# A change to a kernel

A Trainium2 kernel in raw Bass. Each change is traced through the code before it is run; then its result is given, and at the end why.

## The inputs

From the reference program:

~~~python
D_MODEL = 2048
BATCH = 1
SEQ = 256
DEPTH = 2
MIX_WIDTH = D_MODEL
A_HEAD_DIM = 64
A_WIDTH = 3 * D_MODEL // 8
A_Q_HEADS = A_WIDTH // A_HEAD_DIM
A_KV_HEADS = A_Q_HEADS // 3
A_GROUP = A_Q_HEADS // A_KV_HEADS
A_KV_WIDTH = A_KV_HEADS * A_HEAD_DIM
WINDOW = 128
ATTN_BLOCK = 128
ROPE_THETA = 500000.0
ROT_DIM = A_HEAD_DIM // 4
B_WIDTH = D_MODEL // 4
B_CONV_WIDTH = 31
C_HEAD_DIM = 128
C_HEADS = (MIX_WIDTH - A_WIDTH - B_WIDTH) // C_HEAD_DIM
C_WIDTH = C_HEADS * C_HEAD_DIM
C_CONV_WIDTH = 4
CHUNK = 64
EPS = 1e-6
MAX_POS_OFFSET = 4096
COL_SPLITS = (A_WIDTH, A_KV_WIDTH, A_KV_WIDTH, A_WIDTH,
              2 * B_WIDTH, B_WIDTH,
              3 * C_WIDTH, C_HEADS, C_HEADS, C_WIDTH)
IN_COLS = sum(COL_SPLITS)
HEAD_V = 128
N_HEADS_TOTAL = D_MODEL // HEAD_V
DIFF_HEADS = N_HEADS_TOTAL // 2
GLA_HEADS = N_HEADS_TOTAL // 4
RET_HEADS = N_HEADS_TOTAL - DIFF_HEADS - GLA_HEADS
DIFF_QK = HEAD_V // 2
GLA_DK = HEAD_V // 2
GLA_DV = HEAD_V
GLA_TAU = 16.0
def setup_inputs(seed=0):
    out = dict(first_inputs(seed))
    for name, value in second_inputs(seed + 1).items():
        if name != "x":
            out[name + "_2"] = value
    return out
def setup_inputs(seed=0):
    import zlib
    import numpy as np
    out = dict(_drawn_inputs(seed))
    spreads = {}
    factors = {'q_norm_w': 8.0,
     'k_norm_w': 8.0,
     'sinks': 18.779,
     'b_conv_b': 3.23,
     'b_ln_w': 6.011,
     'b_ln_b': 6.714,
     'b_pw_b': 3.665,
     'c_onorm_w': 3.172,
     'gla_gate_b_2': 4.125,
     'head_gain_2': 3.266,
     'ln2_g_2': 3.252,
     'conv_b_2': 3.287,
     'final_g_2': 8.457}
    for name, (base, spread) in spreads.items():
        noise = np.random.default_rng([zlib.crc32(name.encode()), seed]).standard_normal(out[name].shape)
        drawn = base * np.exp(spread * noise) if base else spread * noise
        out[name] = __import__('jax').numpy.asarray(drawn.astype(out[name].dtype))
    for name, factor in factors.items():
        out[name] = (out[name] * factor).astype(out[name].dtype)
    return out
~~~

## The kernel

This version passes the check below. Parts that the changes do not touch are left out, as marked.

~~~python
from contextlib import ExitStack
import math
import numpy as np
import concourse.bass as bass
from concourse import mybir
F32 = mybir.dt.float32
F32R = mybir.dt.float32r
I32 = mybir.dt.int32
ACT = mybir.ActivationFunctionType
ALU = mybir.AluOpType
AX = mybir.AxisListType
MUL, ADD, SUB, MAX, MIN, GE = ALU.mult, ALU.add, ALU.subtract, ALU.max, ALU.min, ALU.is_ge
D, T, IN1, IN2, DFF = 2048, 256, 6668, 6176, 5632
NEG = -1.0e30
LEVELS = (1, 2, 4, 8, 16, 32, 64)
NRAW, NW = 3, 4
KP = 2
def shape_constants():
    f = np.float32
    j = np.arange(128)[:, None]
    i = np.arange(128)[None, :]
    c1 = [np.eye(128), (j <= i) * 1.0, np.where(i >= j, 0.0, NEG)]
# ... lines 23 to 44 left out
    cos = np.tile(np.cos(ang.astype(np.float64)), (4, 1))
    sin = np.tile(np.sin(ang.astype(np.float64)), (4, 1))
# ... lines 47 to 62 left out
    def __init__(self, sem, names):
        self.sem, self.names = sem, names
        self.place = {n: i + 1 for i, n in enumerate(names)}
        self.count = 0
        assert len(self.place) == len(names)
    def __call__(self, name):
        assert self.names[self.count] == name, (name, self.names[self.count])
        self.count += 1
        return self.sem, 1
    def at(self, name):
        return self.sem, self.place[name]
class Count:
    def __init__(self, sem):
        self.sem = sem
    def __call__(self):
        return self.sem, 1
    def at(self, n):
        return self.sem, n + 1
class Chunk:
    def __init__(self, index, phase, l, name, width, kp, tiles):
        self.index, self.phase, self.l, self.name = index, phase, l, name
        self.width, self.kp, self.tiles = width, kp, tiles
        self.end = tiles[-1][0]
class Engine:
    def __init__(self):
        self.evacs, self.gens, self.flags = [], [], set()
    def pump(self):
        for lst in (self.evacs, self.gens):
            for g in list(lst):
                if next(g, "end") == "end":
                    lst.remove(g)
    def until(self, *names):
        while not self.flags.issuperset(names):
            yield
def walk(e, chunks):
    def product(ch):
        for n in range(len(ch.tiles)):
            need = e.needs(ch, n)
            while need not in e.flags:
                e.pump()
            e.tile(ch, n)
            if ch.phase in ("1o", "2o") and ch.name == 3 and n in (2, 4, 6):
                e.flags.add(f"free{n // 2 - 1}")
            if n < len(ch.tiles) - 1:
                e.pump()
# ... lines 108 to 121 left out
    def enter(r):
        e.flags.intersection_update({f"{n}{c}" for n in ("free", f"h{r}") for c in range(4)} | {"prm", "set up"})
# ... lines 124 to 180 left out
MERGED = {"1o": [k for _, t in MERGE1 for k in t], "2o": [k for _, t in MERGE2 for k in t]}
ROUND = {"1o": 0, "2o": 2}
def plan_of(a):
    plan, chunks = [], {}
    def add(phase, l, name, mat, segs, kts, row0=0, order=None):
        width = sum(s[1] for s in segs)
        kp = kts if kts * width <= KP * 512 else KP
        tiles = []
        for k in order or range(0, kts, kp):
            tiles.append((len(plan), k))
            plan.append((mat, segs, width, row0 + k, kp))
        chunks[phase, l, name] = Chunk(len(chunks), phase, l, name, width, kp, tiles)
# ... lines 193 to 210 left out
def program(nc, a, out):
    with ExitStack() as ctx:
        def sb(name, shape, dt=F32):
            return ctx.enter_context(nc.sbuf_tensor(name, shape, dt))
        def sem(name):
            return ctx.enter_context(nc.semaphore(name))
        def steps(name, names):
            return Steps(sem(name), names)
        def count(name):
            return Count(sem(name))
        T, A, V, G, Y = nc.tensor, nc.scalar, nc.vector, nc.gpsimd, nc.sync
        X = sb("X", [128, 2, D])
        Ah = sb("Ah", [128, 16, 256], F32R)
        Al = sb("Al", [128, 16, 256], F32R)
        RAW = sb("RAW", [128, NRAW, KP * 512])
        WH = sb("WH", [128, NW, KP * 512], F32R)
        WL = sb("WL", [128, NW, KP * 512], F32R)
        GT = sb("GT", [128, 16, 256])
        AR = sb("AR", [128, 16896])
        SM = sb("SM", [128, 768])
        with nc.sbuf_tensor("Zh", [128, 8, 256], F32R) as Zh, nc.sbuf_tensor("Zl", [128, 8, 256], F32R) as Zl:
            pass
        ZA = sb("ZA", [128, 4096])
        ONES = sb("ONES", [128, 128])
        C1 = sb("C1", [128, 1544])
        PRM = sb("PRM", [128, 1258])
        PB = sb("PB", [128, 864])
        PS = ctx.enter_context(nc.psum_tensor("PS", [128, 8, 512], F32))
        scr = nc.dram_tensor("bias_scratch", [8, 128, 512], F32, kind="Internal")
        lt_scr = nc.dram_tensor("lt_scratch", [48, 32, 32], F32, kind="Internal")
        base_scr = nc.dram_tensor("base_scratch", [48, 32, 32], F32, kind="Internal")
        ident = C1[:, 0:128]
        UINC = C1[:, 128:256]
        MINC = C1[:, 256:384]
        MS = [C1[:, 384 + 128 * n:512 + 128 * n] for n in range(7)]
        MATT = C1[:, 1280:1536]
        MCAU = C1[:, 1408:1536]
        INVF = C1[:, 1536:1544]
        EPS = SM[:, 766:767]
        def ar(o, *shape, of=AR):
            n = int(np.prod(shape))
            v = of[:, o:o + n]
            if len(shape) == 2:
                v = v.rearrange("p (a b) -> p a b", b=shape[1])
            elif len(shape) == 3:
                v = v.rearrange("p (a b c) -> p a b c", b=shape[1], c=shape[2])
            return v
        def za(o, *shape):
            return ar(o, *shape, of=ZA)
        def flat(v):
            return v.rearrange("p a b -> p (a b)")
        def two(v):
            return v.rearrange("p (a b) -> p a b", b=256)
        def by128(v):
            return v.rearrange("p (a b) -> p a b", b=128)
        def bank(b, n=512):
            return PS[:, b, 0:n]
        def prow(s):
            return PS[:, 2 * s:2 * s + 2, :].rearrange("p b n -> p (b n)")
        def ptile(s, c):
            return PS[:, 2 * s + c // 2, 256 * (c % 2):256 * (c % 2) + 256]
        plan, chunks = plan_of(a)
        in_order = sorted(chunks.values(), key=lambda ch: ch.index)
        def raw_view(j):
            n = plan[j][4] * plan[j][2]
            return RAW[:, j % NRAW, 0:n] if plan[j][4] == KP else SM[:, 240:240 + n]
# ... lines 277 to 296 left out
        LL = range(2)
        R4, R3, R2 = range(4), range(3), range(2)
# ... lines 299 to 303 left out
        def per_layer(names):
            return [f"{l}.{n}" for l in LL for n in names]
# ... lines 306 to 361 left out
        for i in range(len(items) + 3):
# ... lines 363 to 366 left out
            if 0 <= i - 1 < 12:
                ad += [f"{n}{i - 1}" for n in ("rs", "rc", "nm")]
            if 0 <= i - 2 < 12:
                ap += [f"tr{i - 2}"]
                aa_ += [f"tc{i - 2}"]
            if 0 <= i - 3 < 12:
                ap += [f"pv{i - 3}"]
                ad += [f"gt{i - 3}"]
        ad += ["gate0", "gate1"]
        a_act, a_pe, a_dve = steps("a_act", per_layer(aa_)), steps("a_pe", per_layer(ap)), steps("a_dve", per_layer(ad))
        fa, fp, fd = [], [], []
        for name, _ in C2CH:
            if name in ("gv", "rv", "dv0", "dv1"):
                fa += [name + ".0", name + ".1"]
            elif name != "ga":
                fa += [name + ".sc0", name + ".sc1"]
                fp += [name + ".tr"]
                fa += [name + ".q", name + ".k"] if name == "gqk" else [name + (".th" if name in ("gr", "rg") else ".cp")]
                fd += [name + ".g"] if name in ("gr", "rg") else []
        s_act, s_pe, s_dve = steps("leave2_act", per_layer(fa)), steps("leave2_pe", per_layer(fp)), steps("leave2_dve", per_layer(fd))
        lev_pe, lev_act, lev_dve = [], [], []
        for i in range(26):
            for d in R2:
                n, k = divmod(i - d, 3)
                if 0 <= n < 8:
                    lev_pe += [f"cs{d}{n}"] if k == 0 else [f"sc{d}{n}x", f"sc{d}{n}"] if k == 2 else []
                    lev_act += [f"ex{d}{n}"] if k == 1 else []
            for d in (1, 0):
                n, k = divmod(i - d, 3)
                lev_dve += [f"pa{d}{n - 1}"] if k == 0 and 1 <= n < 9 else [f"qk{d}{n}"] if k == 1 and 0 <= n < 8 else []
        ga_ = ["le", "za", "ze", "zl", "zi"] + lev_act
        gd = ["l0", "l1", "l2", "l3", "l4", "l5", "one", "gatc", "zu", "zc", "zd", "zn", "zm", "zp", "zs", "la", "at0", "at"] + lev_dve
        gp = ["gat", "z0", "z1", "dgx", "dg"] + lev_pe + ["go0", "go1", "gm0", "gm1"]
        ga_ += ["gh0", "gs0", "gh1", "gs1", "gl0", "gr0", "gl1", "gr1"]
        gd += ["gn0", "gg00", "gg01", "gn1", "gg10", "gg11"]
        g_act, g_pe, g_dve = steps("gla_act", per_layer(ga_)), steps("gla_pe", per_layer(gp)), steps("gla_dve", per_layer(gd))
        PLACES = 44
        PVAT = [8 * p + (16, 16, 16, 14)[p] for p in R4]
        OMAT = [8 * p + (20, 20, 20, 16)[p] for p in R4]
        ONAT = [8 * p + (23, 23, 23, 18)[p] for p in R4]
        da, dp, dd = [], [], []
        for t in range(PLACES):
            h, k = divmod(t, 4)
            dp += [f"tr{h - 2}"] if k == 0 and 2 <= h < 10 else []
            dp += [f"s{h}x", f"s{h}"] if k == 0 and h < 8 else []
            dp += [f"{n}{p}" for p in R4 for n, at in (("pv", PVAT[p]), ("om", OMAT[p])) if t == at]
            da += [f"ex{h}{k - 2}{i}" for i in R2] if h < 8 and k in (2, 3) else []
            da += [f"pt{h - 2}"] if k == 1 and 2 <= h < 10 else []
            da += [n + str(p) for p in R4 for two_, at in ((("oh", "os"), PVAT[p] + 1), (("ol", "or"), OMAT[p] + 1)) if t == at for n in two_]
            dd += [f"{n}" for p in R4 if t == ONAT[p] for n in (f"on{p}", f"og{p}0", f"og{p}1")]
            dd += [f"{n}{h}{k - 1}" for n in ("sb", "mx", "mn")] if h < 8 and k in (1, 2) else []
            dd += [f"{n}{h - 1}{k // 3}" for n in ("rc", "rl", "pa", "pb")] if k in (0, 3) and 1 <= h < 9 else []
        d_act, d_pe, d_dve = steps("diff_act", per_layer(da)), steps("diff_pe", per_layer(dp)), steps("diff_dve", per_layer(dd))
        ra = ["zab", "zexp", "ul"] + [f"e{k}{h}" for h in R4 for k in (1, 2)]
        rp = ["rot0", "rot1"]
        rd = ["z", "u", "c0", "c1", "ur", "cm", "cp", "sp", "lg"] + [f"{n}{h}" for h in R4 for n in ("ge", "le", "ad")]
        rd += [f"{n}{g}" for g in R2 for n in ("sn", "co", "ro")]
        for g in R2:
            rp += [f"sc{g}0", f"sc{g}1", f"ov{g}", f"om{g}"]
            rd += [f"ct{g}{e}{j}" for e in R2 for j in R2] + [f"on{g}", f"og{g}0", f"og{g}1"]
            ra += [f"{n}{g}" for n in ("oh", "os", "ol", "or")]
        r_act, r_pe, r_dve = steps("ret_act", per_layer(ra)), steps("ret_pe", per_layer(rp)), steps("ret_dve", per_layer(rd))
        ups = range(22)
        f_act = steps("up_act", [f"{l}.{c}.{n}" for l in LL for c in ups for n in ("sc0", "sc1", "ct0", "ct1", "ct2", "ct3", "th", "hi")])
        f_pe = steps("up_pe", [f"{l}.{c}.tr" for l in LL for c in ups])
        f_dve = steps("up_dve", [f"{l}.{c}.{n}" for l in LL for c in ups
                                 for n in ("a0", "a1", "a2", "a3", "b0", "b1", "b2", "b3", "th", "zz", "lo")])
        QW, KW, SK, ALG, DTB, LAMP, RDL = [], [], [], [], [], [], []
        rowloads = []
        def row(lst, src, n):
            o = sum(r[2] for r in rowloads)
            rowloads.append((o, src, n))
            lst.append(PB[:, o:o + n])
        for l in LL:
            row(QW, a["q_norm_w"][l], 64)
        for l in LL:
            row(KW, a["k_norm_w"][l], 64)
        for l in LL:
            row(SK, a["sinks"][l], 12)
        for l in LL:
            row(ALG, a["c_a_log"][l], 6)
        for l in LL:
            row(DTB, a["c_dt_bias"][l], 6)
        for l in LL:
            row(LAMP, a["diff_lambda_2"][l].rearrange("a b -> (a b)"), 256)
        for l in LL:
            row(RDL, a["ret_decay_logit_2"][l].rearrange("a b -> (a b)"), 8)
        ROPE = PB[:, 832:864]
        SINT, COST = ROPE[:, 0:16], ROPE[:, 16:32]
        POS = SM[:, 760:762]
        col, prm_rows = {}, []
        def add_rows(key, src2d):
            col[key] = sum(r.shape[0] for r in prm_rows)
            prm_rows.append(src2d)
        def chan(v):
            return v.rearrange("(c p) -> c p", p=128)
        for l in LL:
            add_rows(("norm", l), chan(a["norm_w"][l]))
            add_rows(("bcw", l), a["b_conv_w"][l].rearrange("k (c p) -> (k c) p", p=128))
            add_rows(("bcb", l), chan(a["b_conv_b"][l]))
            add_rows(("blw", l), chan(a["b_ln_w"][l]))
            add_rows(("blb", l), chan(a["b_ln_b"][l]))
            add_rows(("bpb", l), chan(a["b_pw_b"][l]))
# ... lines 470 to 478 left out
        STAGE = 10752
        def P(key, c=0, n=1):
            return PRM[:, col[key] + c:col[key] + c + n]
        GAIN = [("norm", 0), ("norm", 1), ("ln1", 0), ("ln2", 0), ("ln1", 1), ("ln2", 1)]
        JUNK, NARROW = ar(12288, 512), ar(10240, 256)
        SS = SM[:, 64:72].rearrange("p (t c) -> p t c", t=2)
        RSTD = SM[:, 72:74]
        HOT, RB = AR[0:32, 4096:4608], AR[0:32, 4608:4616]
        BIASROW = [AR[:, 5120 + 512 * h:5632 + 512 * h] for h in range(8)]
        lam0 = [0.8 - 0.6 * math.exp(-0.3 * l) for l in LL]
        Q = ar(0, 18, 256)
        TM, UU = ar(0, 12, 128), ar(1536, 12, 128)
        DT, LT, RV = ar(4608, 12, 128), ar(6144, 12, 128), ar(6144, 12, 128)
        XT, LX = ar(7680, 6, 128), ar(8448, 6, 128)
        KB, AA, TTM = ar(9216, 6, 256), ar(9216, 12, 128), ar(10752, 12, 128)
        NS2 = [ar(9216 + 1024 * i, 1024) for i in (0, 1, 0)]
        NS = [NS2[r // 2][:, 512 * o:512 * o + 512] for r, o in enumerate((0, 1, 1, 0, 0, 1))]
        NB = (4, 5, 6, 5, 4, 5)
        QK, QT, SQT = ar(12288, 2, 1024), ar(14336, 10, 256), ar(14336, 2, 1024)
        PW = ar(4608, 4, 512)
        RT = [ar(16384 + 128 * i, 128).rearrange("p (h d) -> p h d", d=8) for i in R4]
        SBUFS = [ar(12288 + 512 * i, 512) for i in R4]
        OA = ar(0, 6, 256)
        OB = [ar(9216, 512), ar(0, 512)]
        OSQ = [ar(9728, 512), ar(512, 512)]
        TMP, TMF, ACC, HB, TB = za(0, 2, 512), za(0, 1024), za(1024, 4, 256), za(2048, 4, 256), za(2048, 4, 256)
        VV = za(3584, 2, 256)
        LOWER = SM[:, 560:688]
        BASE, BTMP = ZA[0:48, 3072:4096].rearrange("p (c i) -> p c i", i=32), SM[0:48, 272:528]
        BA = SM[:, 80:104].rearrange("p (t n) -> p t n", t=2)
        def tn(o):
            return SM[:, o:o + 12].rearrange("p (t n) -> p t n", t=2)
        BETA, Z, GG, GC = tn(104), tn(116), tn(128), tn(184)
        Zf, Gf, Ef, Uf, Cf = [SM[:, o:o + 12] for o in (116, 128, 140, 152, 164)]
        NEA, XG = SM[:, 176:182], SM[:, 196:202]
        KSS = SM[:, 208:240]
        AM = [SM[:, 240 + 8 * i:242 + 8 * i] for i in R4]
        AES = [SM[:, 242 + 8 * i:244 + 8 * i] for i in R4]
        ARS = [SM[:, 244 + 8 * i:246 + 8 * i] for i in R4]
# ... lines 518 to 520 left out
        RQK, RVV, GV = za(1024, 4, 256), za(2048, 2, 512), za(3072, 2, 512)
        DQ, DV, GQ, GK = ar(0, 8, 256), ar(2048, 2, 1024), ar(4096, 2, 256), ar(4608, 2, 256)
        LA, EE, QKE, GQK = ar(5120, 2, 2, 256), ar(6144, 2, 512), [ar(7168 + 1024 * d, 2, 512) for d in R2], ar(4096, 2, 512)
        SPZ = [ar(6144 + 1024 * k, 1024) for k in R4]
        AT, W2, MB, BI = ar(9216, 4, 2, 256), ar(11264, 2304), ar(13568, 896), ar(4096, 8, 384)
        GA = SM[:, 0:64].rearrange("p (t n) -> p t n", t=2)
        GAT, GW = ar(14464, 2, 256), ar(14976, 2, 256)
        GO, GSQ = [ar(14464 + 1024 * g, 512) for g in R2], [ar(14976 + 1024 * g, 512) for g in R2]
        LM, NL = SM[:, 106:108], SM[:, 104:105]
        DD, E1, E2 = ar(11264, 4, 384), ar(12800, 384), ar(13184, 384)
        R0, RP, RN = ar(13568, 384), ar(13952, 384), ar(14336, 384)
        CO, SI, RO = ar(14720, 256), ar(14976, 256), ar(15232, 128)
        CT, TP, RO_, RSQ = ar(15360, 2, 512), ar(15360, 2, 512), ar(16384, 512), ar(12800, 512)
        LG, RZ, RE, RU, RC = [SM[:, 112 + 8 * i:120 + 8 * i] for i in range(5)]
        SC = [ar(7168 + 2048 * i, 2, 512) for i in R2]
        PT = [ar(8192 + 2048 * i, 2, 512) for i in R2]
        MX = [[SM[:, 160 + 16 * i + 8 * q:162 + 16 * i + 8 * q] for q in R2] for i in R2]
        RS = [[SM[:, 164 + 16 * i + 8 * q:166 + 16 * i + 8 * q] for q in R2] for i in R2]
        CV = [ar(6144, 4, 256), ar(7168, 4, 256)]
        TH = [ar(8192, 2, 256), ar(8704, 2, 256)]
        UT = [ar(9216, 2, 512), ar(10240, 2, 512)]
        FG, XN = ar(4096, D), ar(0, 2, D)
        def head(b, e):
            return PS[:, b, 128 * e:128 * e + 128]
        def pair_of(g, p):
            return 2 * g + p // 2, p % 2
        def x_at(ch):
            return x_added.at(sum(1 for o in in_order if o.index < ch.index and o.phase in ("1o", "2o", "dn")))
# ... lines 549 to 567 left out
        def merged_at(tag, l, k):
            return 8 * (ROUND[tag] + l) + MERGED[tag].index(k)
        ROUND_OF = {"1": lambda l: l, "2": lambda l: 2 + 2 * l, "up": lambda l: 3 + 2 * l}
        FIRST = {"1": C1CH[0][0], "2": C2CH[0][0], "up": 0}
        def needs(ch, n):
            k = ch.tiles[n][1]
            if FIRST.get(ch.phase, None) == ch.name:
                return f"h{ROUND_OF[ch.phase](ch.l)}{k // 4}"
            return f"m{k}" if ch.phase in ("1o", "2o") and ch.name == 0 else ""
        def round_of(ch):
            return ROUND_OF[ch.phase](ch.l)
        last_h = {0: ("1", 0, C1CH[-1][0]), 1: ("1", 1, C1CH[-1][0]), 2: ("2", 0, C2CH[-1][0]), 4: ("2", 1, C2CH[-1][0]),
                  3: ("up", 0, 21), 5: ("up", 1, 21)}
        before = {1: chunks["1o", 0, 3], 2: chunks["1o", 1, 3], 3: chunks["2o", 0, 3], 4: chunks["up", 0, 21], 5: chunks["2o", 1, 3]}
        prm_parts, at = [[], []], 0
# ... lines 583 to 592 left out
        def gt_index(r, c, q):
            return 8 * r + 2 * c + q
        def pe_program():
            e = Engine()
            def tr(o, i, n=128):
                return T.transpose(o, i, ident[0:n, 0:n])
            def mm(o, lhs, rhs, start=True, stop=True):
                return T.matmul(o, lhs, rhs, start=start, stop=stop, skip_group_check=True)
# ... lines 601 to 633 left out
            def add_x(ch):
                pass
            def boot():
                T.wait_ge(ident_in, 16)
            def turn_x(c, q, b):
                for k in R2:
                    for t in R2:
                        o = 512 * c + 256 * q + 128 * k
                        ins = tr(PS[:, b, 256 * k + 128 * t:256 * k + 128 * t + 128], X[:, t, o:o + 128])
                ins.then_inc(*p_tr())
# ... lines 644 to 703 left out
            def leave_narrow(ch, n):
                s, key = ch.index % 2, f"{ch.phase}.{ch.l}"
                yield
                T.wait_ge(*n_act.at(key + ".copy"))
                for k in R2:
                    ins = tr(PS[:, 2 * s + k, 256:256 + n], NARROW[0:n, 128 * k:128 * k + 128], n)
                ins.then_inc(*n_pe(key))
                yield
                e.flags.add(ch.name)
            def leave_first(ch):
                if ch.name == "ba":
                    return (yield from leave_narrow(ch, 12))
                if ch.name in ("qa0", "qa1"):
                    e.flags.add(ch.name)
                    return
                if ch.name == "va":
                    e.flags.add("va")
                yield from leave_turn(ch, e_act, e_pe, "va.z" if ch.name == "va" else ch.name)
            def leave_second(ch):
                if ch.name == "ga":
                    return (yield from leave_narrow(ch, 32))
                if ch.name in ("gv", "rv", "dv0", "dv1"):
                    e.flags.add(ch.name)
                    return
                yield from leave_turn(ch, s_act, s_pe, ch.name)
            def merged(tag, l):
                for name, tiles in MERGE1 if tag == "1o" else MERGE2:
                    yield from e.until(name)
                    e.flags.update(f"m{k}" for k in tiles)
                    yield
                e.flags.add("merged")
            def mixer_b(l):
                def m(s):
                    return f"{l}.{s}"
# ... lines 738 to 772 left out
                def m(s):
                    return f"{l}.{s}"
# ... lines 775 to 917 left out
            def mixer_a(l):
                def m(s):
                    return f"{l}.{s}"
# ... lines 921 to 945 left out
                for i in range(15):
                    if i == 3:
                        yield from e.until("va")
                    if i < 12:
                        t, h0 = items[i]
                        W = 128 + 128 * t
# ... lines 952 to 963 left out
                    if 0 <= i - 2 < 12:
                        t, h0 = items[i - 2]
                        W = 128 + 128 * t
# ... lines 967 to 974 left out
                    if 0 <= i - 3 < 12:
                        t, h0 = items[i - 3]
                        W = 128 + 128 * t
# ... lines 978 to 996 left out
            def gla(l):
                def m(s):
                    return f"{l}.{s}"
# ... lines 1000 to 1017 left out
                def scores(q, k, tiles, names):
                    for c in R2:
                        for t, (jt, it) in enumerate(tiles):
                            for i in R2:
                                at = slice(64 * i, 64 * i + 64)
                                o = 256 * c + 128 * t
                                ins = mm(PS[:, names[2] + i, o:o + 128], k[at, c, 128 * jt:128 * jt + 128], q[at, c, 128 * it:128 * it + 128])
                                if c == 1 and t == len(tiles) - 1:
                                    ins.then_inc(*g_pe(m(names[i])))
# ... lines 1027 to 1032 left out
                for i in range(26):
                    for d in R2:
# ... lines 1035 to 1037 left out
                        if k == 0:
                            T.wait_ge(*g_dve.at(m(f"pa{d}{n - 1}" if n else "at")))
                            for c in R2:
                                for t in R2:
# ... lines 1042 to 1067 left out
            def diff(l):
                def m(s):
                    return f"{l}.{s}"
                yield from e.until("gla", "dq0", "dk0")
                T.wait_ge(*g_act.at(m("gl1")))
                for t in range(PLACES):
# ... lines 1074 to 1078 left out
                    if k == 0 and 2 <= h < 10:
                        T.wait_ge(*d_dve.at(m(f"pb{h - 2}1")))
                        if h > 2:
                            T.wait_ge(*d_act.at(m(f"pt{h - 3}")))
# ... lines 1083 to 1087 left out
                    if k == 0 and h < 8:
                        T.wait_ge(*s_act.at(f"{l}.dk{h // 4}.cp"))
                        if h > 0:
                            T.wait_ge(*d_dve.at(m(f"sb{h - 1}1")))
                        for q in R2:
                            for i in R2:
# ... lines 1094 to 1115 left out
            def ret(l):
                def m(s):
                    return f"{l}.{s}"
# ... lines 1119 to 1123 left out
                T.wait_ge(*s_act.at(f"{l}.rqk.cp"))
                T.wait_ge(*d_dve.at(m("sb71")))
                for g in R2:
                    mm(bank(6 + g), RO, flat(RQK[:, 2 * g:2 * g + 2, :])).then_inc(*r_pe(m(f"rot{g}")))
# ... lines 1128 to 1166 left out
            def close():
                pass
# ... lines 1169 to 1172 left out
        def act_program():
# ... lines 1174 to 1176 left out
            def split(upto):
                while taken[0] < min(upto, len(plan)):
                    j = taken[0]
                    n = plan[j][4] * plan[j][2]
                    A.wait_ge(*raw_at[j])
                    if j >= NW:
                        A.wait_ge(*w_used.at(j - NW))
                    act(WH[:, j % NW, 0:n], raw_view(j), ACT.Copy).then_inc(*w_hi())
                    taken[0] += 1
            def tile(ch, n):
                split(ch.tiles[n][0] + NW)
            def add_x(ch):
                pass
            def boot():
                A.dma_start(C1[:, 0:128], a["c1"][:, 0:128]).then_inc(ident_in, 16)
                for dst, src in prm_parts[0]:
                    A.dma_start(dst, src).then_inc(prm0_in, 16)
# ... lines 1194 to 1253 left out
            def scaled(dst, ch, sems, names, o=0, n=512):
                A.wait_ge(*w_used.at(ch.end))
                A.wait_ge(*p_rs.at(2 * round_of(ch) + 1))
                for t in R2:
                    act(dst[:, t, 0:n], PS[:, 2 * (ch.index % 2) + t, o:o + n], ACT.Copy, scale=RSTD[:, t:t + 1]).then_inc(*sems(names[t]))
            def leave_narrow(ch, n, dst):
                s, key = ch.index % 2, f"{ch.phase}.{ch.l}"
                A.wait_ge(*w_used.at(ch.end))
                A.wait_ge(*p_rs.at(2 * round_of(ch) + 1))
                act(NARROW[0:n, 0:256], PS[0:n, 2 * s, 0:256], ACT.Copy).then_inc(*n_act(key + ".copy"))
                yield
                yield
                A.wait_ge(*n_pe.at(key))
                for t in R2:
                    act(dst[:, t, 0:n], PS[:, 2 * s + t, 256:256 + n], ACT.Copy, scale=RSTD[:, t:t + 1]).then_inc(*n_act(f"{key}.out{t}"))
                e.flags.add(ch.name)
            def tanh_conv(ch, q0, w):
                l, s = ch.l, ch.index % 2
                k = f"{l}.{ch.name}"
                yield
                A.wait_ge(*e_dve.at(f"{k}.d3{w - 1}"))
                act(TMF[:, 0:256 * w], flat(Q[:, q0:q0 + w, :]), ACT.Tanh).then_inc(*e_act(k + ".th"))
                if w == 2:
                    A.wait_ge(*p_lo.at(8 * l + 7))
                    act(flat(GT[:, 10:12, :]), prow(s)[:, 512:1024], ACT.Tanh, scale=0.5).then_inc(*e_act(k + ".zt"))
# ... lines 1279 to 1355 left out
            def merged(tag, l):
                first = True
                r = l if tag == "1o" else 2 + 2 * l
                for name, tiles in MERGE1 if tag == "1o" else MERGE2:
# ... lines 1360 to 1363 left out
                    A.wait_ge(*{"c": lambda: c_dve.at(f"{l}.hg12"), "b": lambda: b_dve.at(f"{l}.out"), "a": lambda: a_dve.at(f"{l}.gate1"),
                                "gla": lambda: g_dve.at(f"{l}.gg11"), "diff0": lambda: d_dve.at(f"{l}.og11"),
                                "diff1": lambda: d_dve.at(f"{l}.og31"), "ret": lambda: r_dve.at(f"{l}.og11")}[name]())
                    for k in tiles:
                        act(Ah[:, k:k + 2, :], GT[:, k:k + 2, :], ACT.Copy).then_inc(*m_hi())
# ... lines 1369 to 1371 left out
            def mixer_b(l):
                def m(s):
                    return f"{l}.{s}"
# ... lines 1375 to 1402 left out
                for c2 in R2:
                    A.wait_ge(*b_pe.at(m(f"pw{c2}")))
                    for e_ in R2:
                        co = 2 * c2 + e_
                        act(TB[:, co, :], PS[:, 4 + c2, 256 * e_:256 * e_ + 256], ACT.Identity, bias=P(("bpb", l), co),
                            scale=0.25).then_inc(*b_act(m(f"pb{co}")))
                    yield
                e.flags.add("pw")
# ... lines 1411 to 1413 left out
                def m(s):
                    return f"{l}.{s}"
# ... lines 1416 to 1441 left out
                def squares(r):
                    A.wait_ge(*e_dve.at(m(f"qkv{(2 * r + 1) // 4}.si")))
                    if r >= 4:
                        A.wait_ge(*c_dve.at(m(f"nq{r - 4}")))
                    act(NS[r], flat(Q[:, 2 * r:2 * r + 2, :]), ACT.Square).then_inc(*c_act(m(f"nsq{r}")))
# ... lines 1447 to 1506 left out
            def mixer_a(l):
                def m(s):
                    return f"{l}.{s}"
# ... lines 1510 to 1527 left out
                for i in range(15):
# ... lines 1529 to 1541 left out
                    if 0 <= i - 2 < 12:
                        W = 128 + 128 * items[i - 2][0]
# ... lines 1544 to 1552 left out
                def m(s):
                    return f"{l}.{s}"
# ... lines 1555 to 1569 left out
                yield
                A.wait_ge(*g_act.at(m("zl")))
                act(u, x, ACT.Exp, scale=-1.0).then_inc(*g_act(m("zi")))
                for _ in range(4):
                    yield
                yield from e.until("gqk")
                yield
                for i in range(26):
                    for d in R2:
                        n, k = divmod(i - d, 3)
                        if 0 <= n < 8 and k == 1:
                            A.wait_ge(*g_pe.at(m(f"cs{d}{n}")))
                            if n > 0:
                                A.wait_ge(*g_dve.at(m(f"qk{d}{n - 1}")))
                            act(EE[:, d, :], bank(4 + 2 * d), ACT.Exp).then_inc(*g_act(m(f"ex{d}{n}")))
                    yield
                e.flags.add("levels")
                yield
                for g in R2:
                    A.wait_ge(*g_pe.at(m(f"go{g}")))
                    act(GO[g], bank(4 + g), ACT.Copy).then_inc(*g_act(m(f"gh{g}")))
                    A.wait_ge(*g_act.at(m(f"gh{g}")))
                    act(GSQ[g], GO[g], ACT.Square).then_inc(*g_act(m(f"gs{g}")))
                yield
                yield from e.until("gr")
                for g in R2:
                    A.wait_ge(*g_pe.at(m(f"gm{g}")))
                    act(GSQ[g], bank(4 + g), ACT.Ln, bias=EPS, scale=1.0 / 128).then_inc(*g_act(m(f"gl{g}")))
                    A.wait_ge(*g_act.at(m(f"gl{g}")))
                    act(GSQ[g], GSQ[g], ACT.Exp, scale=-0.5).then_inc(*g_act(m(f"gr{g}")))
                yield
                e.flags.add("gla")
            def diff(l):
                def m(s):
                    return f"{l}.{s}"
                yield from e.until("gla", "dq0", "dk0")
                for t in range(PLACES):
                    if t == 16:
                        yield from e.until("dq1", "dk1")
                    if t in PVAT:
                        yield from e.until(f"dv{PVAT.index(t) // 2}")
                    h, k = divmod(t, 4)
                    if h < 8 and k in (2, 3):
                        q = k - 2
                        s3 = two(SC[h % 2][:, q, :])
                        A.wait_ge(*d_dve.at(m(f"mn{h}{q}")))
                        for i in R2:
                            act(s3[:, i, :], s3[:, i, :], ACT.Exp, bias=MX[h % 2][q][:, i:i + 1],
                                accum_out=RS[h % 2][q][:, i:i + 1]).then_inc(*d_act(m(f"ex{h}{q}{i}")))
                    if k == 1 and 2 <= h < 10:
                        A.wait_ge(*d_pe.at(m(f"tr{h - 2}")))
                        act(PT[(h - 2) // 2 % 2][:, h % 2, :], bank(4), ACT.Copy).then_inc(*d_act(m(f"pt{h - 2}")))
                    for p in R4:
                        o, sq = PT[p % 2][:, 0, :], PT[p % 2][:, 1, :]
                        if t == PVAT[p] + 1:
                            A.wait_ge(*d_pe.at(m(f"pv{p}")))
                            act(o, bank(5), ACT.Copy).then_inc(*d_act(m(f"oh{p}")))
                            A.wait_ge(*d_act.at(m(f"oh{p}")))
                            act(sq, o, ACT.Square).then_inc(*d_act(m(f"os{p}")))
                        elif t == OMAT[p] + 1:
                            A.wait_ge(*d_pe.at(m(f"om{p}")))
                            act(sq, bank(5), ACT.Ln, bias=EPS, scale=1.0 / 128).then_inc(*d_act(m(f"ol{p}")))
                            A.wait_ge(*d_act.at(m(f"ol{p}")))
                            act(sq, sq, ACT.Exp, scale=-0.5).then_inc(*d_act(m(f"or{p}")))
                    yield
                    if t in (ONAT[1], PLACES - 1):
                        e.flags.add(f"diff{t // (PLACES - 1)}")
            def ret(l):
                def m(s):
                    return f"{l}.{s}"
                yield from e.until("gla")
                A.wait_ge(*r_dve.at(m("z")))
                act(RE, RZ, ACT.Abs).then_inc(*r_act(m("zab")))
                A.wait_ge(*r_act.at(m("zab")))
                act(RE, RE, ACT.Exp, scale=-1.0).then_inc(*r_act(m("zexp")))
                yield
                A.wait_ge(*r_dve.at(m("c1")))
                act(RE, RU, ACT.Ln).then_inc(*r_act(m("ul")))
                yield
                yield
                for hd in R4:
                    if hd == 0:
                        A.wait_ge(*r_dve.at(m("lg")))
                        A.wait_ge(c3_in, 16 * (l + 1))
                    else:
                        A.wait_ge(*r_dve.at(m(f"ad{hd - 1}")))
                    act(E1, RP, ACT.Exp, scale=LG[:, hd:hd + 1]).then_inc(*r_act(m(f"e1{hd}")))
                    act(E2, RN, ACT.Exp, scale=LG[:, 4 + hd:5 + hd]).then_inc(*r_act(m(f"e2{hd}")))
                    yield
                yield from e.until("rqk", "rv")
                yield
                for g in R2:
                    yield
                    A.wait_ge(*r_pe.at(m(f"ov{g}")))
                    if g == 1:
                        A.wait_ge(*r_dve.at(m("og01")))
                    act(RO_, bank(6), ACT.Copy).then_inc(*r_act(m(f"oh{g}")))
                    A.wait_ge(*r_act.at(m(f"oh{g}")))
                    act(RSQ, RO_, ACT.Square).then_inc(*r_act(m(f"os{g}")))
                    yield
                    yield from e.until("rg")
                    A.wait_ge(*r_pe.at(m(f"om{g}")))
                    act(RSQ, bank(7), ACT.Ln, bias=EPS, scale=1.0 / 128).then_inc(*r_act(m(f"ol{g}")))
# ... lines 1673 to 1703 left out
            def close():
                pass
# ... lines 1706 to 1709 left out
        def dve_program():
# ... lines 1711 to 1714 left out
            def tile(ch, n):
                split(ch.tiles[n][0] + NW)
            def split(upto):
                while taken[0] < min(upto, len(plan)):
                    j = taken[0]
                    w = plan[j][4] * plan[j][2]
                    V.wait_ge(*w_hi.at(j))
                    tt(WL[:, j % NW, 0:w], raw_view(j), WH[:, j % NW, 0:w].bitcast(F32), SUB).then_inc(*w_lo())
                    taken[0] += 1
            def add_x(ch):
                c = ch.name if ch.phase in ("1o", "2o") else ch.name[1]
                xs = X[:, :, 512 * c:512 * c + 512]
                V.wait_ge(*w_used.at(ch.end))
                if added[0] >= 4:
                    V.wait_ge(*x_added.at(added[0] - 4))
                s = ch.index % 2
                tt(xs, PS[:, 2 * s:2 * s + 2, :], xs, ADD).then_inc(*x_added())
                added[0] += 1
            def boot():
                V.memset(EPS, 1e-6).then_inc(*u_dve("eps"))
                V.memset(ONES[:, :], 1.0).then_inc(*u_dve("ones"))
                V.wait_ge(*u_pe.at("prm0"))
                cp(PRM[:, 0:128], PS[:, 7, 0:128]).then_inc(*u_dve("prm0"))
            def sum_squares(r):
                V.wait_ge(*p_sq.at(8 * r + 7))
                red(RSTD, SS, AX.X, ADD).then_inc(*p_sum())
            def gain_x(r, c, q, b):
                k0 = 4 * c + 2 * q
                assert gained[0] == gt_index(r, c, q)
                V.wait_ge(*p_tr.at(gained[0]))
                if r == 0:
                    V.wait_ge(*u_dve.at("prm0"))
                gain = P(GAIN[r], k0, 2).unsqueeze(2).broadcast_to([128, 2, 256])
                tt(GT[:, k0:k0 + 2, :], two(PS[:, b, :]), gain, MUL).then_inc(*p_gt())
                gained[0] += 1
# ... lines 1750 to 1821 left out
            def leave_narrow(ch):
                yield
                yield
                e.flags.add(ch.name)
            def gate(ch, t0, n, o, act_steps, dve_steps, th, name):
                l, s = ch.l, ch.index % 2
                gt = flat(GT[:, t0:t0 + n, :])
                V.wait_ge(*act_steps.at(f"{l}.{th}"))
                stt(gt, gt, 1.0, prow(s)[:, o:o + 256 * n], ADD, MUL).then_inc(*dve_steps(f"{l}.{name}"))
# ... lines 1831 to 1867 left out
            def leave_second(ch):
                l, n = ch.l, ch.name
                if n == "ga":
                    return (yield from leave_narrow(ch))
                if n in ("gv", "rv", "dv0", "dv1"):
                    e.flags.add(n)
                    return
                yield
                yield
                if n in ("gr", "rg"):
                    gate(ch, 8 if n == "gr" else 12, 4, 0, s_act, s_dve, n + ".th", n + ".g")
                e.flags.add(n)
            def merged(tag, l):
                for name, tiles in MERGE1 if tag == "1o" else MERGE2:
                    yield from e.until(name)
                    for k in tiles:
                        V.wait_ge(*m_hi.at(merged_at(tag, l, k)))
                        tt(Al[:, k:k + 2, :], GT[:, k:k + 2, :], Ah[:, k:k + 2, :].bitcast(F32), SUB).then_inc(*m_lo())
                    e.flags.update(f"m{k}" for k in tiles)
                    yield
                e.flags.add("merged")
            def mixer_b(l):
                def m(s):
                    return f"{l}.{s}"
# ... lines 1892 to 1933 left out
                def m(s):
                    return f"{l}.{s}"
# ... lines 1936 to 2055 left out
            def mixer_a(l):
                def m(s):
                    return f"{l}.{s}"
# ... lines 2059 to 2098 left out
                for i in range(15):
# ... lines 2100 to 2115 left out
                    if 0 <= i - 1 < 12:
# ... lines 2117 to 2120 left out
                        V.wait_ge(*a_dve.at(m(f"rs{i - 1}")))
                        rcp(ARS[b], ARS[b]).then_inc(*a_dve(m(f"rc{i - 1}")))
                        V.wait_ge(*a_dve.at(m(f"rc{i - 1}")))
                        tt(s3, s3, ARS[b].unsqueeze(2).broadcast_to([128, 2, W]), MUL).then_inc(*a_dve(m(f"nm{i - 1}")))
                    if 0 <= i - 3 < 12:
# ... lines 2126 to 2139 left out
            def gla(l):
                def m(s):
                    return f"{l}.{s}"
                LP = LAMP[l].rearrange("p (a b) -> p a b", b=64)
# ... lines 2144 to 2194 left out
                for i in range(26):
                    for d in (1, 0):
                        n, k = divmod(i - d, 3)
                        if k == 0 and 1 <= n < 9:
                            pv = PS[:, 4 + 2 * d:6 + 2 * d, :]
                            V.wait_ge(*g_pe.at(m(f"sc{d}{n - 1}")))
                            if n < 8:
# ... lines 2202 to 2208 left out
                                pred(blocks, mask.unsqueeze(1).unsqueeze(1).broadcast_to([128, 4, 2, 128]),
                                     pv.rearrange("p b (c t n) -> p (b c) t n", t=2, n=128)).then_inc(*g_dve(m(f"pa{d}{n - 1}")))
                            else:
                                cp(AT[:, :, d, 128 - 128 * d:256 - 128 * d],
                                   pv.rearrange("p b (c t n) -> p (b c) t n", t=2, n=128)[:, :, 0, :]).then_inc(*g_dve(m(f"pa{d}7")))
                        if 0 <= n < 8 and k == 1:
                            V.wait_ge(*g_act.at(m(f"ex{d}{n}")))
                            tt(QKE[d], GQK, EE[:, d, :].unsqueeze(1).broadcast_to([128, 2, 512]), MUL).then_inc(*g_dve(m(f"qk{d}{n}")))
                    yield
                e.flags.add("levels")
                yield
                yield
                yield from e.until("gr")
                V.wait_ge(*s_dve.at(f"{l}.gr.g"))
                for g in R2:
                    V.wait_ge(*g_act.at(m(f"gr{g}")))
                    tt(GO[g], GO[g], GSQ[g], MUL).then_inc(*g_dve(m(f"gn{g}")))
                    V.wait_ge(*g_dve.at(m(f"gn{g}")))
                    for i in R2:
                        j = 8 + 2 * g + i
                        stt(GT[:, j, :], GO[g][:, 256 * i:256 * i + 256], P(("hg", l), j), GT[:, j, :], MUL, MUL).then_inc(*g_dve(m(f"gg{g}{i}")))
                yield
                e.flags.add("gla")
            def diff(l):
                def m(s):
                    return f"{l}.{s}"
                yield from e.until("gla", "dq0", "dk0")
                V.wait_ge(bias_in, 128 * (l + 1))
                V.wait_ge(*g_dve.at(m("l5")))
                for t in range(PLACES):
                    if t == 16:
                        yield from e.until("dq1", "dk1")
                    if t in PVAT:
                        yield from e.until(f"dv{PVAT.index(t) // 2}")
                    h, k = divmod(t, 4)
                    for p in R4:
                        if t == ONAT[p]:
                            o, sq = PT[p % 2][:, 0, :], PT[p % 2][:, 1, :]
                            V.wait_ge(*d_act.at(m(f"or{p}")))
                            tt(o, o, sq, MUL).then_inc(*d_dve(m(f"on{p}")))
                            V.wait_ge(*d_dve.at(m(f"on{p}")))
                            for i in R2:
                                j = 2 * p + i
                                ts(GT[:, j, :], o[:, 256 * i:256 * i + 256], P(("hg", l), j), float(np.float32(1.0 - lam0[l])),
                                   MUL, MUL).then_inc(*d_dve(m(f"og{p}{i}")))
                    if k in (1, 2) and h < 8:
                        q = k - 1
                        s3, mx = two(SC[h % 2][:, q, :]), MX[h % 2][q]
                        bias = BI[:, h, 128 - 128 * q:384 - 128 * q].unsqueeze(1).broadcast_to([128, 2, 256])
                        V.wait_ge(*d_pe.at(m(f"s{h}")))
                        stt(s3, PS[:, 6:8, 256 * q:256 * q + 256], 0.125, bias, MUL, ADD).then_inc(*d_dve(m(f"sb{h}{q}")))
                        V.wait_ge(*d_dve.at(m(f"sb{h}{q}")))
                        red(mx, s3, AX.X, MAX).then_inc(*d_dve(m(f"mx{h}{q}")))
                        V.wait_ge(*d_dve.at(m(f"mx{h}{q}")))
                        ts(mx, mx, -1.0, None, MUL).then_inc(*d_dve(m(f"mn{h}{q}")))
                    if k in (0, 3) and 1 <= h < 9:
                        q = k // 3
                        s3, rs = two(SC[(h - 1) % 2][:, q, :]), RS[(h - 1) % 2][q]
                        V.wait_ge(*d_act.at(m(f"ex{h - 1}{q}1")))
                        rcp(rs, rs).then_inc(*d_dve(m(f"rc{h - 1}{q}")))
                        V.wait_ge(*d_dve.at(m(f"rc{h - 1}{q}")))
                        tt(rs[:, 1:2], rs[:, 1:2], NL, MUL).then_inc(*d_dve(m(f"rl{h - 1}{q}")))
                        ts(s3[:, 0, :], s3[:, 0, :], rs[:, 0:1], None, MUL).then_inc(*d_dve(m(f"pa{h - 1}{q}")))
                        V.wait_ge(*d_dve.at(m(f"pa{h - 1}{q}")))
                        stt(s3[:, 0, :], s3[:, 1, :], rs[:, 1:2], s3[:, 0, :], MUL, ADD).then_inc(*d_dve(m(f"pb{h - 1}{q}")))
                    yield
                    if t in (ONAT[1], PLACES - 1):
                        e.flags.add(f"diff{t // (PLACES - 1)}")
            def ret(l):
                def m(s):
                    return f"{l}.{s}"
                yield from e.until("gla")
                ts(RZ, RDL[l], -1.0, None, MUL).then_inc(*r_dve(m("z")))
                yield
                V.wait_ge(*r_act.at(m("zexp")))
                ts(RU, RE, 1.0, None, ADD).then_inc(*r_dve(m("u")))
                V.wait_ge(*r_dve.at(m("u")))
                ts(RC, RU, -1.0, None, ADD).then_inc(*r_dve(m("c0")))
                V.wait_ge(*r_dve.at(m("c0")))
                tt(RC, RE, RC, SUB).then_inc(*r_dve(m("c1")))
                yield
                V.wait_ge(*r_act.at(m("ul")))
                rcp(RU, RU).then_inc(*r_dve(m("ur")))
                V.wait_ge(*r_dve.at(m("ur")))
                tt(RC, RC, RU, MUL).then_inc(*r_dve(m("cm")))
                V.wait_ge(*r_dve.at(m("cm")))
                tt(RC, RC, RE, ADD).then_inc(*r_dve(m("cp")))
                V.wait_ge(*r_dve.at(m("cp")))
                stt(LG, RZ, 0.0, RC, MAX, ADD).then_inc(*r_dve(m("sp")))
                V.wait_ge(*r_dve.at(m("sp")))
                ts(LG, LG, -1.0, None, MUL).then_inc(*r_dve(m("lg")))
                yield
                for h in R4:
                    V.wait_ge(*r_act.at(m(f"e2{h}")))
                    stt(E1, R0, 0.0, E1, GE, MUL).then_inc(*r_dve(m(f"ge{h}")))
                    stt(E2, R0, 0.0, E2, ALU.is_le, MUL).then_inc(*r_dve(m(f"le{h}")))
                    V.wait_ge(*r_dve.at(m(f"le{h}")))
                    tt(DD[:, h, :], E1, E2, ADD).then_inc(*r_dve(m(f"ad{h}")))
                    yield
                yield from e.until("rqk", "rv")
                co, si = CO.unsqueeze(1).broadcast_to([128, 2, 256]), SI.unsqueeze(1).broadcast_to([128, 2, 256])
                for g in R2:
                    src = RQK[:, 2 * g:2 * g + 2, :]
                    V.wait_ge(*r_pe.at(m(f"rot{g}")))
                    tt(two(TP[:, g, :]), two(bank(6 + g)), si, MUL).then_inc(*r_dve(m(f"sn{g}")))
                    tt(src, src, co, MUL).then_inc(*r_dve(m(f"co{g}")))
                    V.wait_ge(*r_dve.at(m(f"co{g}")))
                    tt(src, src, two(TP[:, g, :]), ADD).then_inc(*r_dve(m(f"ro{g}")))
# ... lines 2317 to 2319 left out
                for g in R2:
# ... lines 2321 to 2332 left out
                    for i in R2:
                        j = 12 + 2 * g + i
                        stt(GT[:, j, :], RO_[:, 256 * i:256 * i + 256], P(("hg", l), j), GT[:, j, :], MUL, MUL).then_inc(*r_dve(m(f"og{g}{i}")))
                    yield
                e.flags.add("ret")
# ... lines 2338 to 2363 left out
            def close():
                V.wait_ge(*p_rs.at(13))
                V.wait_ge(*x_gained.at(3))
                for c in R2:
                    o = slice(1024 * c, 1024 * c + 1024)
                    ts(XN[:, 1, o], XN[:, 1, o], RSTD[:, 1:2], None, MUL).then_inc(*n_dve())
# ... lines 2370 to 2383 left out
            def narrow(phase, l, name):
                j = chunks[phase, l, name].end
                mat, segs, width, row, kp = plan[j]
                src = mat[128 * row:128 * (row + kp), segs[0][0]:segs[0][0] + width].rearrange("(k p) n -> p k n", p=128)
                G.dma_start(raw_view(j).rearrange("p (k n) -> p k n", k=kp), src).then_inc(narrow_in, 16)
            def base(l):
                def m(s):
                    return f"{l}.{s}"
# ... lines 2392 to 2444 left out
            def load_x(c):
                o = slice(512 * c, 512 * c + 512)
                Y.dma_start(X[:, :, o], a["x"][0, :, o].rearrange("(t p) n -> p t n", p=128)).then_inc(x_in[c], 16)
# ... lines 2448 to 2469 left out
        def _(eng):
            pe_program()
        @block.scalar
        def _(eng):
            act_program()
        @block.vector
        def _(eng):
            dve_program()
        @block.gpsimd
        def _(eng):
            pool_program()
        @block.sync
        def _(eng):
            sp_program()
_INS = ["x", "positions", "norm_w", "w_in", "q_norm_w", "k_norm_w", "sinks", "b_conv_w", "b_conv_b", "b_ln_w",
# ... lines 2485 to 2487 left out
def kernel(**inputs):
# ... lines 2489 to 2492 left out
    for name, arr in list(((n, inputs[n]) for n in _INS)) + list(shape_constants().items()):
        arr = np.ascontiguousarray(arr)
        arrays[f"in_{name}"] = arr
        aps[name] = nc.dram_tensor(f"in_{name}", arr.shape, mybir.dt.from_np(arr.dtype), kind="ExternalInput").ap()
    out = nc.dram_tensor("out_0", (1, T, D), F32, kind="ExternalOutput").ap()
# ... lines 2498 to 2501 left out
~~~

## The check

Each version is built for the chip and then run in the instruction-level simulator with its race detector on. The run must end, and the outputs must be finite and agree with the reference within bounds. A version can fail by a data race, a semaphore race, a deadlock, NaN or inf, wrong values, a read of memory that it has not written, or a refusal by the build. The simulator fills memory that was never written with NaN and refuses most reads of bytes that still belong to an earlier tile.

## Change 1, to the kernel above

~~~diff
--- before.py
+++ after.py
@@ -415,7 +415,7 @@
             da += [n + str(p) for p in R4 for two_, at in ((("oh", "os"), PVAT[p] + 1), (("ol", "or"), OMAT[p] + 1)) if t == at for n in two_]
             dd += [f"{n}" for p in R4 if t == ONAT[p] for n in (f"on{p}", f"og{p}0", f"og{p}1")]
             dd += [f"{n}{h}{k - 1}" for n in ("sb", "mx", "mn")] if h < 8 and k in (1, 2) else []
-            dd += [f"{n}{h - 1}{k // 3}" for n in ("rc", "rl", "pa", "pb")] if k in (0, 3) and 1 <= h < 9 else []
+            dd += [f"{n}{h - 1}{q}" for q in R2 for n in ("rc", "rl", "pa", "pb")] if k == 0 and 1 <= h < 9 else []
         d_act, d_pe, d_dve = steps("diff_act", per_layer(da)), steps("diff_pe", per_layer(dp)), steps("diff_dve", per_layer(dd))
         ra = ["zab", "zexp", "ul"] + [f"e{k}{h}" for h in R4 for k in (1, 2)]
         rp = ["rot0", "rot1"]
@@ -1618,6 +1618,8 @@
                                 accum_out=RS[h % 2][q][:, i:i + 1]).then_inc(*d_act(m(f"ex{h}{q}{i}")))
                     if k == 1 and 2 <= h < 10:
                         A.wait_ge(*d_pe.at(m(f"tr{h - 2}")))
+                        if h >= 6 and h % 2 == 0:
+                            A.wait_ge(*d_dve.at(m(f"og{h // 2 - 3}1")))
                         act(PT[(h - 2) // 2 % 2][:, h % 2, :], bank(4), ACT.Copy).then_inc(*d_act(m(f"pt{h - 2}")))
                     for p in R4:
                         o, sq = PT[p % 2][:, 0, :], PT[p % 2][:, 1, :]
@@ -2261,8 +2263,7 @@
                         red(mx, s3, AX.X, MAX).then_inc(*d_dve(m(f"mx{h}{q}")))
                         V.wait_ge(*d_dve.at(m(f"mx{h}{q}")))
                         ts(mx, mx, -1.0, None, MUL).then_inc(*d_dve(m(f"mn{h}{q}")))
-                    if k in (0, 3) and 1 <= h < 9:
-                        q = k // 3
+                    for q in R2 if k == 0 and 1 <= h < 9 else ():
                         s3, rs = two(SC[(h - 1) % 2][:, q, :]), RS[(h - 1) % 2][q]
                         V.wait_ge(*d_act.at(m(f"ex{h - 1}{q}1")))
                         rcp(rs, rs).then_inc(*d_dve(m(f"rc{h - 1}{q}")))
~~~

### Trace

1. Hunks in order.
 - The `dd` list: the names rc, rl, pa, pb for both q are now listed at k == 0. Before, q = 1 was listed at k == 3. This touches the places of semaphore `diff_dve`.
 - ACT `diff`: a new wait on `og{h // 2 - 3}1` stands before the `pt` copy from bank 4 into `PT`.
 - DVE `diff`: the q = 1 normalisation of `SC`, `RS` moves from t = 4h+3 to t = 4h.

2. Do the names still match the increments? At t = 4 (h=1, k=0) the list gives rc00, rl00, pa00, pb00, rc01, rl01, pa01, pb01. The loop `for q in R2 if k == 0 and 1 <= h < 9 else ()` parses as a choice between R2 and an empty tuple, and emits the same order. At t = 20 it gives rc40..pb41. At t = 32 it gives rc70..pb71. At t = 23 only on0, og00, og01 remain, in the list and in the code. At t = 35 both are empty. `Steps.__call__` asserts the order and is satisfied. `at(name)` computes places from the list, so sb71 and og11 move consistently.

3. Does the earlier q = 1 block have its data? At t = 4, ACT has ex01 at t = 3, and DVE waits `d_act.at(ex{h - 1}{q}1)`, that is ex011. Its ACT predecessor waits mn01 from DVE t = 2. In the middle, t = 20 waits ex411 from ACT t = 19; last, t = 32 waits ex711 from t = 31. All point backwards. Inside the block, rl and pa follow the rc wait. pb waits pa, whose place is above rl's, so `rs[:, 1:2]` is ready. q = 0 and q = 1 use RS at offsets 8 apart and separate halves of SC, so they need no wait between them.

4. Is SC or RS reused too soon? `sb60` at DVE t = 25 writes SC[0] and waits s6. PE issues tr4 before s6, and matmuls complete in order, so tr4 has finished reading. ex60 overwrites RS[0][0] after mn60, later in DVE order than pb41. This closes.

5. What did the late pb1 order for others? PE tr{h-2} waits `pb{h - 2}1`. For tr4 at t = 24 that was DVE t = 23, after on0, og00, og01 of the same place. Now pb41 is at t = 20, before them. pt4 at ACT t = 25 writes PT[0][:, 0], the `o` that og00 and og01 read. The old chain is gone.
 The new wait: h = 6 gives og01 for pt4; h = 8 gives og11 before pt6 (t = 33) overwrites PT[1]. pt5 and pt7 write the other half, `sq`, read by on0 and on1. They follow pt4 and pt6 on ACT, so the same waits cover them. h = 2 and 4 are first uses of PT[0] and PT[1]. This closes exactly.

6. Does the new ACT wait form a cycle? og01 is DVE t = 23 and waits or0, at ACT t = 21, which waits om0 at PE t = 20. og11 is DVE t = 31, waiting or1 at ACT t = 29, then om1 at PE t = 28. The ACT waits sit at t = 25 and 33, so every edge goes to an earlier place, in code that yields once per t on the printed engines. No cycle appears.

7. Bank 5: pv1 at PE t = 24 overwrites what ol0 reads at ACT t = 21. The old chain tr4 → pb41 → on0 → or0 covered this and no longer does. The pt3 wait is not enough, because pt3 is issued before ol0 at t = 21. PE's own waits for pv are in left-out lines.
 Evidence from p = 3: pv3 is at PE t = 38, ol2 at ACT t = 37, and on2 at DVE t = 39. Even before the change, no pb1 chain reached ol2: tr7 at t = 36 waited only DVE t = 35, and pt7 precedes ol2 at t = 37. The passing code therefore needs some other wait there. The generators build pv by p, so an explicit wait on the previous pair is probable for p = 1 and 2 as well, but it is not printed.

8. Bank 4: tr waits `pt{h - 3}` explicitly before overwriting. Banks 6 and 7: s{h} waits `sb{h - 1}1` explicitly, and ret's rot waits sb71. Neither leaned on pb1. PT at 8192 and 10240 replaces gla data (QKE, AT). In gla these are operands of PE products, and tr0 comes after them in PE order; diff's start also waits gl1. NL is read at t = 4 for q = 0 already, so q = 1 adds no earlier read.

9. New operands: none differ in shape, engine or memory; only order changed.

10. Weighing: the riskiest new access is pt4 overwriting PT[0] while og0 reads it, closed by `A.wait_ge(*d_dve.at(m(f"og{h // 2 - 3}1")))`. The residual doubt is bank 5 at pv1 and pv2, where the deciding lines are left out and the p = 3 case speaks for an explicit wait. The forecast is a pass, with a data race as the alternative.

Verdict before the run: it passes the check (chance of passing: 84 in 100).

### Result

The version passed the check. It also gave the right result on a Trainium2 chip.

## Why change 1 passed

A near version failed with a data race:

~~~text
RaceCondition: Single-core race (core 0)
WRITE(AR) without proper synchronization with prior op READ(AR) which is DVE instruction #1395, but this WRITE is only synchronized with DVE instructions through #1392.
Prior Instruction I-25369 : DVE TensorScalarPtr wait:S[diff_dve]>=77 out=[dt.float32@GT_set:[[4096, 128], [1, 256]]] in=[dt.float32@AR_set+8192:[[16896, 128], [1, 256]], dt.float32@PRM_set+245:[[1258, 128], [1, 1]], 0.800000011920929] op0=AluOpType.mult reverse0=False op1=AluOpType.mult reverse1=False apply_transpose=False is_tensor_scalar_addr=False is_scalar_tensor_tensor=False is_tensor_tensor_scan=False negate_second_output=False  update:S[diff_dve]++1
[cut]
~~~

From that version to this one:

~~~diff
--- before.py
+++ after.py
@@ -1619,4 +1619,6 @@
                     if k == 1 and 2 <= h < 10:
                         A.wait_ge(*d_pe.at(m(f"tr{h - 2}")))
+                        if h >= 6 and h % 2 == 0:
+                            A.wait_ge(*d_dve.at(m(f"og{h // 2 - 3}1")))
                         act(PT[(h - 2) // 2 % 2][:, h % 2, :], bank(4), ACT.Copy).then_inc(*d_act(m(f"pt{h - 2}")))
                     for p in R4:
~~~

The easiest place to break is `PT[0][:, 0, :]`, which is `AR` from 8192. For p = 0, DVE reads it as `o` in on0, og00 and og01 at t = 23, and ACT overwrites it with pt4 at t = 25. pt4 waits for tr4, and tr4 waits for `pb{h - 2}1`, that is pb41. Once pb41 runs at t = 20, before on0, that chain no longer covers the `o` reads. The added `A.wait_ge(*d_dve.at(m(f"og{h // 2 - 3}1")))` restores the order: og01 before pt4, and og11 before pt6 on `PT[1]`.

The near version lacks only this wait. Its message names a DVE read of `AR_set+8192`, 256 wide, written to the start of `GT` with scale 0.8 after `S[diff_dve]>=77`. In layer 0, 36 sb/mx/mn names and 40 rc/rl/pa/pb names precede on0, so on0 is place 77 and the reader is og00. The writer is likely pt4; the message does not name it.

The rule comes from the message: a write must be synchronised with prior reads of the same bytes, and a wait on an earlier DVE place does not cover later DVE reads. No cycle arises, since or0 (ACT t = 21) and or1 (t = 29) precede the new waits at t = 25 and 33.

The trace in hindsight. The forecast was right. Step 5 decided it: it saw that pb41 had moved ahead of on0, og00 and og01, and that the new wait closes pt4 and pt6. Step 6 correctly excluded a cycle.

Step 7 rested on left-out PE waits and on a guess from p = 3. The passing run shows no bank 5 race in the simulator, and the chip run gave the right result. Which line orders pv1 after ol0 is still not printed. Step 8's statement that tr0 follows the gla products is backed by the order in which PE runs the generators, with parts of gla left out.

To carry over. When a step is moved earlier on an engine and another engine waits on that step's semaphore place, list the reads that used to precede it and check that each later overwrite of those bytes is still ordered after them, for example by its own wait or by one that its engine has already passed.
